# A change to a kernel

A Trainium2 kernel in Tile. Each change is traced through the code before it is run; then its result is given, and at the end why.

## The inputs

From the reference program:

~~~python
D_MODEL = 2048
BATCH = 1
SEQ = 256
DEPTH = 1
DILATED_GROUPS = ((128, 1), (512, 4), (2048, 16))
N_ATTN_GROUPS = len(DILATED_GROUPS)
HEADS_PER_GROUP = 4
HEAD_DIM = 128
N_ATTN_HEADS = N_ATTN_GROUPS * HEADS_PER_GROUP
QKV_W = N_ATTN_HEADS * HEAD_DIM
ATTN_OUT = HEADS_PER_GROUP * HEAD_DIM
REL_BUCKETS = 32
REL_MAX_DIST = 2048
D_INNER = 2 * D_MODEL
SSM_HEAD_DIM = 64
SSM_HEADS = D_INNER // SSM_HEAD_DIM
SSM_GROUPS = 8
HEADS_PER_SSM_GROUP = SSM_HEADS // SSM_GROUPS
D_STATE = 128
CONV_K = 4
CHUNK = 128
CONV_DIM = D_INNER + 2 * SSM_GROUPS * D_STATE
D_FF = ((8 * D_MODEL // 3 + 255) // 256) * 256
SPLITS = (QKV_W, QKV_W, QKV_W, D_INNER, CONV_DIM, SSM_HEADS, D_MODEL, D_MODEL)
N_IN = sum(SPLITS)
EPS = 1e-6
kernel_name = "hybrid_dilated_attn_ssd_gated_block"
_drawn_inputs = setup_inputs
def setup_inputs(seed: int = 0) -> dict:
    key = jax.random.key(seed)
    ks = jax.random.split(key, 24)
    f32 = jnp.float32
    def nrm(k, shape, s):
        return jax.random.normal(k, shape, f32) * s
    dt0 = jnp.exp(jax.random.uniform(ks[10], (DEPTH, SSM_HEADS), f32)
                  * (math.log(0.1) - math.log(0.001)) + math.log(0.001))
    return {
        "x": nrm(ks[0], (BATCH, SEQ, D_MODEL), 1.0),
        "c": nrm(ks[1], (BATCH, D_MODEL), 1.0),
        "rel_bias": nrm(ks[2], (REL_BUCKETS, N_ATTN_HEADS), 0.5),
        "norm1_w": 1.0 + nrm(ks[3], (DEPTH, D_MODEL), 0.05),
        "norm2_w": 1.0 + nrm(ks[4], (DEPTH, D_MODEL), 0.05),
        "w_mod": nrm(ks[5], (DEPTH, D_MODEL, 6 * D_MODEL), D_MODEL ** -0.5),
        "b_mod": nrm(ks[6], (DEPTH, 6 * D_MODEL), 0.01),
        "w_in": nrm(ks[7], (DEPTH, D_MODEL, N_IN), D_MODEL ** -0.5),
        "conv_w": nrm(ks[8], (DEPTH, CONV_K, CONV_DIM), CONV_K ** -0.5),
        "conv_b": nrm(ks[9], (DEPTH, CONV_DIM), 0.01),
        "dt_bias": dt0 + jnp.log(-jnp.expm1(-dt0)),
        "a_log": jnp.log(jax.random.uniform(ks[11], (DEPTH, SSM_HEADS), f32, 1.0, 16.0)),
        "d_skip": 1.0 + nrm(ks[12], (DEPTH, SSM_HEADS), 0.1),
        "ssm_norm_w": 1.0 + nrm(ks[13], (DEPTH, D_INNER), 0.05),
        "w_attn_proj": nrm(ks[14], (DEPTH, ATTN_OUT, D_MODEL), ATTN_OUT ** -0.5),
        "w_ssm_proj": nrm(ks[15], (DEPTH, D_INNER, D_MODEL), D_INNER ** -0.5),
        "w_out": nrm(ks[16], (DEPTH, D_MODEL, D_MODEL), D_MODEL ** -0.5),
        "w_ffn_in": nrm(ks[17], (DEPTH, D_MODEL, 2 * D_FF), D_MODEL ** -0.5),
        "w_ffn_out": nrm(ks[18], (DEPTH, D_FF, D_MODEL), D_FF ** -0.5),
        "final_norm_w": 1.0 + nrm(ks[19], (D_MODEL,), 0.05),
    }
def setup_inputs(seed=0):
    import zlib
    import numpy as np
    out = dict(_drawn_inputs(seed))
    spreads = {}
    factors = {'b_mod': 3.679, 'conv_b': 8.0, 'd_skip': 4.319, 'ssm_norm_w': 3.217}
    for name, (base, spread) in spreads.items():
        noise = np.random.default_rng([zlib.crc32(name.encode()), seed]).standard_normal(out[name].shape)
        drawn = base * np.exp(spread * noise) if base else spread * noise
        out[name] = __import__('jax').numpy.asarray(drawn.astype(out[name].dtype))
    for name, factor in factors.items():
        out[name] = (out[name] * factor).astype(out[name].dtype)
    return out
~~~

## The kernel

This version passes the check below. Parts that the changes do not touch are left out, as marked.

~~~python
import math
from contextlib import ExitStack
import numpy as np
import concourse.bass as bass
import concourse.tile as tile
from concourse import mybir
from concourse._compat import with_exitstack
F32 = mybir.dt.float32
FR = mybir.dt.float32r
AF = mybir.ActivationFunctionType
OP = mybir.AluOpType
AX = mybir.AxisListType
P = 128
D = 2048
S = 256
KT = D // P
DFF = 5632
DI = 4096
NH = 64
EPS = 1e-6
DILATIONS = (1, 4, 16)
REL_BUCKETS = 32
REL_MAX_DIST = 2048
NEG = -1.0e30
Q0, K0, V0, Z0, XS0, B0, C0, DT0, GA0, GS0 = (
    0, 1536, 3072, 4608, 8704, 12800, 13824, 14848, 14912, 16960)
NDIST = 384
def bucket_onehot():
    exact = REL_BUCKETS // 2
    oh = np.zeros((REL_BUCKETS + 1, len(DILATIONS), NDIST), np.float32)
    for g, dil in enumerate(DILATIONS):
        for i in range(NDIST):
# ... lines 33 to 44 left out
            oh[b, g, i] = 1.0
    return oh
class Stream:
    def __init__(self, emit_load, emit_split, emit_products):
        self.load, self.split, self.products = emit_load, emit_split, emit_products
        self.queue, self.tasks, self.it, self.credit = [], [], 0, 0.0
    def spawn(self, gen):
        t = {"gen": gen, "last": (-1, ""), "next": None, "banks": 0}
        self.tasks.append(t)
        self._advance(t, "")
        return t
    def _advance(self, t, kind):
        t["last"] = (self.it, kind)
        t["next"] = next(t["gen"], None)
        if t["next"] is None:
            self.tasks.remove(t)
    def finish(self, t):
        while t["next"] is not None:
            self._advance(t, t["next"][0])
    def vector_steps(self):
        for t in list(self.tasks):
            if t["next"] is None:
                continue
            kind, cost = t["next"][:2]
            if kind == "D" and t["last"][0] < self.it and self.credit > 0:
                self.credit -= cost
                t["banks"] = 0
                self._advance(t, "D")
    def tensor_steps(self):
        for t in list(self.tasks):
            if t["next"] is None or t["next"][0] != "P":
                continue
            banks = t["next"][1]
            if sum(o["banks"] for o in self.tasks) + banks > 3:
                continue
            if t["last"][0] < self.it or t["next"][2:]:
                t["banks"] += banks
                self._advance(t, "P")
                self.credit += 0.8
    def add(self, chunk):
        self.queue.append(chunk)
    def run(self, budget, until=0):
        while len(self.queue) > until:
            cur = self.queue.pop(0)
            if "parts" not in cur:
                cur["parts"] = self.split(cur)
            if cur["before"]:
                cur["before"]()
            if self.queue and "parts" not in self.queue[0]:
                self.queue[0]["parts"] = self.split(self.queue[0])
            self.it += 1
            self.credit = min(self.credit + budget * cur["time"] - cur["evac"], 3.0)
            self.vector_steps()
            self.products(cur)
            self.tensor_steps()
            if cur["after"]:
                cur["after"]()
# ... lines 102 to 107 left out
):
# ... lines 109 to 111 left out
     w_attn_proj, w_ssm_proj, w_out, w_ffn_in, w_ffn_out) = (
# ... lines 113 to 115 left out
    const = ctx.enter_context(tc.tile_pool(name="const", bufs=1))
    wraw = ctx.enter_context(tc.tile_pool(name="wraw", bufs=3))
    wsp = ctx.enter_context(tc.tile_pool(name="wsp", bufs=4))
    slots = ctx.enter_context(tc.tile_pool(name="slots", bufs=31))
    tmp = ctx.enter_context(tc.tile_pool(name="tmp", bufs=5))
    small = ctx.enter_context(tc.tile_pool(name="small", bufs=1))
    modp = ctx.enter_context(tc.tile_pool(name="modp", bufs=1))
    psA = ctx.enter_context(tc.tile_pool(name="psA", bufs=5, space=bass.MemoryType.PSUM))
    psB = ctx.enter_context(tc.tile_pool(name="psB", bufs=3, space=bass.MemoryType.PSUM))
    dram = ctx.enter_context(tc.tile_pool(name="dram", bufs=1, space=bass.MemoryType.DRAM))
    ctx.enter_context(tc.manual_schedule())
    uid = [0]
    def nm(s):
        uid[0] += 1
        return f"{s}{uid[0]}"
    def s4(a, b, dt=F32):
        return slots.tile([P, a, b], dt, tag="s", name=nm("s"), padded_shape=[P, a, 1024 // a])
    def t1(w=S):
        return tmp.tile([P, w], F32, tag="t", name=nm("t"), padded_shape=[P, S])
    def t2(w=512):
        return tmp.tile([P, w], F32, tag="w", bufs=3, name=nm("w"), padded_shape=[P, 512])
    def acc():
        return psA.tile([P, 512], F32, tag="a", name=nm("pa"))
    def misc():
        return psB.tile([P, 512], F32, tag="b", name=nm("pb"))
    V, A_, PE = nc.vector, nc.scalar, nc.tensor
    def flat(t):
        return t.rearrange("p a b -> p (a b)")
    ones = const.tile([P, P], F32, name="ones")
    ident = const.tile([P, P], F32, name="ident")
    flip = const.tile([P, P], F32, name="flip")
    triu = const.tile([P, P], F32, name="triu")
    later = const.tile([P, P], F32, name="later")
    epsb = const.tile([P, 1], F32, name="epsb")
    def rows(ap):
        return ap.rearrange("(r p) -> r p", p=P) if len(ap.shape) == 1 else ap.rearrange(
            "j (r p) -> (j r) p", p=P)
    def row_tile(eng, parts):
        r = t1(P)
        o = 0
        for ap, k in parts:
            eng.dma_start(r[o:o + k, :], rows(ap))
            o += k
        return r, o
    def columns(rt, name):
        r, n = rt
        ps = misc()
        PE.transpose(ps[:, :n], r[:n, :], ident[:n, :n])
        t = const.tile([P, n], F32, name=name)
        V.tensor_copy(t, ps[:, :n])
        return t
    r0 = row_tile(nc.sync, [(c, 16), (norm1_w, 16), (b_mod, 96)])
    xt = []
    for ci in range(2):
# ... lines 170 to 179 left out
    cs = const.tile([P, KT], F32, name="cs")
    ch = small.tile([P, KT], F32, name="ch")
    th = small.tile([P, KT], F32, name="th")
    V.tensor_scalar(ch, cT, 0.5, None, op0=OP.mult)
    A_.activation(th, ch, AF.Tanh)
    V.scalar_tensor_tensor(cs, th, 1.0, ch, op0=OP.add, op1=OP.mult)
# ... lines 186 to 191 left out
    def mod_load(sec, cb, kc):
        ws = []
        c0 = sec * D + cb * 512
        for i in range(2):
            w = s4(2, 512)
            r0 = kc * 512 + i * S
            nc.sync.dma_start(w, w_mod[r0:r0 + S, c0:c0 + 512].rearrange("(k p) n -> p k n", p=P))
            ws.append(w)
        return [ws[0][:, 0, :], ws[0][:, 1, :], ws[1][:, 0, :], ws[1][:, 1, :]]
    def mod_load1(sec, cb, kc):
        w = wraw.tile([P, 4, 512], F32, tag="raw", name=nm("wm"))
        c0 = sec * D + cb * 512
        nc.sync.dma_start(w, w_mod[kc * 512:(kc + 1) * 512, c0:c0 + 512].rearrange(
            "(k p) n -> p k n", p=P))
        return [w[:, k, :] for k in range(4)]
    def mod_block(ws, kc, a, kts=None):
        for k in range(4):
            kk = kts[k] if kts else kc * 4 + k
            d = a[:, kk % 2, :]
            if kc == 0 and k < 2:
                V.tensor_scalar(d, ws[k], cs[:, kk:kk + 1], None, op0=OP.mult)
            else:
                V.scalar_tensor_tensor(d, ws[k], cs[:, kk:kk + 1], d, op0=OP.mult, op1=OP.add)
    def mod_sum(a, sec, cb, dst):
        ps = misc()
        for j in range(4):
            for i in range(2):
                PE.matmul(ps[:, j:j + 1], a[:, i, j * P:(j + 1) * P], ones[:, 0:1],
                          start=(i == 0), stop=(i == 1))
        o = cb * 4
        return ps, dst[:, o:o + 4], bmT[:, sec * 16 + o:sec * 16 + o + 4]
    mods = {}
    for name in ("sh1", "sc1", "g1", "sh2", "sc2", "g2"):
        mods[name] = const.tile([P, KT], F32, name=name)
    sh1, sc1, g1, sh2, sc2, g2 = mods.values()
    def rstd_of(ss, n, w):
        r = small.tile([P, w], F32, tag="rs", bufs=4, name=nm("rs"))
        A_.activation(r, ss, AF.Sqrt, bias=epsb, scale=1.0 / n)
        r2 = small.tile([P, w], F32, tag="rr", bufs=4, name=nm("rr"))
        V.reciprocal(r2, r)
        return r2
    def act_of(tiles):
        return lambda kt: tiles[kt // 2][:, kt % 2, :]
    def split_affine(dst, src, s, b):
        A_.activation(dst[:, :S], src, AF.Identity, scale=s, bias=b)
        t = t1()
        V.tensor_scalar(t, src, s, b, op0=OP.mult, op1=OP.add)
        V.tensor_tensor(dst[:, S:], t, dst[:, :S], op=OP.subtract)
    def load_chunk(ch):
        ncol = ch["ncol"]
        raw = wraw.tile([P, 4, ncol], F32, tag="raw", name=nm("w"), padded_shape=[P, 4, 512])
        nc.sync.dma_start(raw, ch["w"][ch["r0"]:ch["r0"] + 512, ch["c0"]:ch["c0"] + ncol].rearrange(
            "(k p) n -> p k n", p=P))
        return raw
    def split_chunk(ch):
        raw = load_chunk(ch)
        got = []
        for k in (0, 2):
            hi = wsp.tile([P, 2, ch["ncol"]], FR, tag="hi", name=nm("hi"), padded_shape=[P, 2, 512])
            A_.copy(hi, raw[:, k:k + 2, :])
            lo = wsp.tile([P, 2, ch["ncol"]], FR, tag="lo", name=nm("lo"), padded_shape=[P, 2, 512])
            V.tensor_tensor(lo, raw[:, k:k + 2, :], hi, op=OP.subtract)
            got += [(hi[:, i, :], lo[:, i, :]) for i in range(2)]
        return got
    def products(ch):
        if ch["accs"] is None:
            ch["accs"] = ch["group"].setdefault("accs", ch["alloc"]())
        accs, parts, act, k0, last = ch["accs"], ch["parts"], ch["act"], ch["k0"], ch["last"]
        if ch["kind"] == "cm":
            for n in range(4):
                for k in range(4):
# ... lines 263 to 265 left out
                    PE.matmul(accs[n], hi[:, n * P:(n + 1) * P], a, start=(kk == 0), stop=False,
                              skip_group_check=True)
                    PE.matmul(accs[n][:, :S], lo[:, n * P:(n + 1) * P], a[:, :S], start=False,
                              stop=(kk == last), skip_group_check=True)
                if k0 + 3 == last:
                    ch["evacf"](n, accs[n])
        elif ch["kind"] == "cm1":
            for n in range(4):
                o = accs[n]
                for k in range(4):
                    kk = k0 + k
                    hi, lo = parts[k]
                    a = act(kk)
                    w1, w2 = hi[:, n * P:(n + 1) * P], lo[:, n * P:(n + 1) * P]
                    PE.matmul(o, w1, a[:, :S], start=(kk == 0 and n % 2 == 0), stop=False,
                              skip_group_check=True)
                    PE.matmul(o, w1, a[:, S:], start=False, stop=False, skip_group_check=True)
                    PE.matmul(o, w2, a[:, :S], start=False, stop=(kk == last), skip_group_check=True)
                if k0 + 3 == last:
                    ch["evacf"](n, o)
        else:
            for ci in range(2):
                o = accs[ci][:, :ch["ncol"]]
                for k in range(4):
                    kk = k0 + k
                    hi, lo = parts[k]
                    a = act(kk)
# ... lines 293 to 298 left out
    st = Stream(load_chunk, split_chunk, products)
    def chunk(kind, w, r0, c0, kc, nk, act, evac, group, cost=0.0, ncol=512, before=None, after=None,
              alloc=None):
        if alloc is None:
            alloc = lambda: [acc() for _ in range(4 if kind[:2] == "cm" else 2)]
        lastc = kc == nk // 4 - 1
        return dict(kind=kind, w=w, r0=r0 + kc * 512, c0=c0, k0=kc * 4, last=nk - 1, act=act,
                    evacf=evac, group=group, ncol=ncol, accs=None, alloc=alloc, before=before,
                    after=after if lastc else None, evac=cost if lastc else 0.0,
                    time=ncol / 512)
    def gemm(kind, w, r0, c0, nk, act, evac, cost=1.4, ncol=512, before=None, after=None):
        group = {}
        for kc in range(nk // 4):
            ch = chunk(kind, w, r0, c0, kc, nk, act, evac, group, cost, ncol,
                       (before or {}).get(kc), after)
            ch["accs"] = None
            ch["alloc"] = (lambda ch=ch: group.get("accs") or [
                acc() for _ in range(4 if kind == "cm" else 2)])
            st.add(ch)
    def evac_sum(dst, ps, scale=None):
        t = t1()
        if scale is None:
            A_.copy(t, ps[:, :S])
            V.tensor_tensor(dst, ps[:, S:], t, op=OP.add)
        else:
            A_.activation(t, ps[:, :S], AF.Copy, scale=scale)
            V.scalar_tensor_tensor(dst, ps[:, S:], scale, t, op0=OP.mult, op1=OP.add)
    xnT = [s4(4, S) for _ in range(4)]
    ssx = small.tile([P, 2], F32, name="ssx")
    for ci in range(2):
        sq = xnT[2 * ci:2 * ci + 2]
        p2 = small.tile([P, 2], F32, tag="p2", bufs=2, name=nm("p2"))
# ... lines 331 to 334 left out
    for ci in range(2):
# ... lines 336 to 338 left out
        ps = misc()
# ... lines 340 to 346 left out
    hact = act_of(hx)
    qT, kT, vt = [s4(4, S) for _ in range(2)] + [None], [s4(4, S), None, None], [None] * 3
    first = [(qT[0], Q0), (kT[0], K0), (qT[1], Q0 + 512)]
    fbank = [psA.tile([P, 512], F32, tag="a", name=nm("fb")) for _ in range(5)] + [misc()]
    groups = [{} for _ in first]
    def first_chunks(cb):
        for f, (t, c0) in enumerate(first):
            st.add(chunk("cm1", w_in, 0, c0, cb, KT, hact,
                         lambda n, ps, t=t: A_.copy(t[:, n, :], ps), groups[f],
                         alloc=lambda f=f: [fbank[2 * f + n // 2][:, (n % 2) * S:(n % 2 + 1) * S]
                                            for n in range(4)]))
    for cb in range(4):
        asc = modp.tile([P, 2, 512], F32, tag="ma", name=nm("ma"))
        ash = s4(2, 512)
# ... lines 361 to 374 left out
        ps = misc()
# ... lines 376 to 394 left out
    vec = {}
    def vectors():
        rt = [row_tile(nc.gpsimd, [(conv_w[0:2], 96)]), row_tile(nc.gpsimd, [(conv_w[2:4], 96)]),
              row_tile(nc.gpsimd, [(conv_b, 48), (norm2_w, 16), (ssm_norm_w, 32)])]
        d2 = small.tile([2, 32], F32, name="d2")
        nc.gpsimd.dma_start(d2, d_skip.rearrange("(t j) -> j t", j=2))
        e2 = small.tile([2, P], F32, name="e2")
        nc.gpsimd.affine_select(e2.rearrange("p (j f) -> p j f", j=2), ones[:2, :].rearrange(
            "p (j f) -> p j f", j=2), pattern=[[1, 2], [0, 64]], compare_op=OP.is_equal, fill=0.0,
            base=0, channel_multiplier=-1)
        yield "D", 0.0
        yield "D", 0.0
        ps = []
        for r, n in rt:
            yield "P", 1
            p = misc()
            PE.transpose(p[:, :n], r[:n, :], ident[:n, :n])
            yield "D", 0.2
            t = const.tile([P, n], F32, name=nm("v"))
            m = n if n == 96 and len(ps) < 2 else 48
            V.tensor_scalar(t[:, :m], p[:, :m], 0.5, None, op0=OP.mult)
            if m < n:
                V.tensor_copy(t[:, m:n], p[:, m:n])
            ps.append(t)
        vec["cw"] = [ps[0][:, :48], ps[0][:, 48:], ps[1][:, :48], ps[1][:, 48:]]
        vec["cb"], vec["n2"], vec["ns"] = ps[2][:, :48], ps[2][:, 48:64], ps[2][:, 64:96]
        yield "P", 1
        p = misc()
        PE.matmul(p[:, :32], e2, d2, start=True, stop=True)
        yield "D", 0.2
        vec["d"] = const.tile([P, 32], F32, name="dcol")
        V.tensor_copy(vec["d"], p[:, :32])
    bias = [None] * 3
    fd = dram.tile([4, 3, NDIST], F32, name="fd")
    def biases():
        tab = small.tile([REL_BUCKETS + 1, 12], F32, name="tab")
        V.memset(tab[REL_BUCKETS:REL_BUCKETS + 1, :], NEG)
        nc.gpsimd.dma_start(tab[:REL_BUCKETS, :], rel_bias)
        ohs = []
        for g in range(3):
            oh = t2(NDIST)[:REL_BUCKETS + 1]
            nc.gpsimd.dma_start(oh, onehot[:, g, :])
            ohs.append(oh)
        yield "D", 0.0
        for g in range(3):
            yield "P", 1
            ps = misc()
            PE.matmul(ps[:4, :NDIST], tab[:, g * 4:(g + 1) * 4], ohs[g], start=True, stop=True)
            yield "D", 0.4
            V.tensor_copy(ohs[g][:4], ps[:4, :NDIST])
            nc.gpsimd.dma_start(fd[:, g, :], ohs[g][:4])
        yield "D", 0.0
        trs = []
        for g in range(3):
            tr = s4(4, S)
            f0 = fd[:, g, :]
            nc.gpsimd.dma_start(tr, bass.AP(tensor=f0.tensor, offset=f0.offset,
                                            ap=[[1, P], [3 * NDIST, 4], [1, S]]))
            trs.append(tr)
        yield "D", 0.0
        for g in range(3):
            bias[g] = s4(4, S)
            for i in range(2):
                yield "P", 1
                ps = misc()
                PE.matmul(ps, flip, flat(trs[g][:, 2 * i:2 * i + 2, :]), start=True, stop=True)
                yield "D", 0.1
                A_.copy(flat(bias[g][:, 2 * i:2 * i + 2, :]), ps)
    def mod_task(secs):
        for sec, dst in secs:
            for cb in range(4):
                a = modp.tile([P, 2, 512], F32, tag="ma", name=nm("ma"))
                for kc in range(4):
                    yield "D", 2.7
                    mod_block(mod_load1(sec, cb, kc), kc, a)
                    yield "D", 0.0
                yield "P", 1
                ps, d, b = mod_sum(a, sec, cb, dst)
                yield "D", 0.1
                V.tensor_tensor(d, ps[:, :4], b, op=OP.add)
    def rows_of(col, dst):
        for cb in range(4):
# ... lines 477 to 486 left out
            yield "D", 0.1
            A_.copy(dst[-1][:, cb % 2, :], ps)
    dtx = const.tile([P, 2, NH], F32, name="dtx")
    nac = const.tile([P, 2, NH], F32, name="nac")
    w2 = const.tile([P, NH], F32, name="w2")
    dtb = t1(NH)
    nc.gpsimd.dma_start(dtb, dt_bias[None, :].to_broadcast([P, NH]))
    negA = small.tile([P, NH], F32, name="negA")
    nc.gpsimd.dma_start(negA, a_log[None, :].to_broadcast([P, NH]))
    acd = dram.tile([NH, S], F32, name="acd")
    def dt_evac(ci, ps):
        V.tensor_tensor(dtx[:, ci, :], ps, dtb, op=OP.add)
    def dt_task():
        sm = lambda: small.tile([P, 2, NH], F32, tag="sm", bufs=3, name=nm("sm"))
        av, ev, pl = sm(), sm(), sm()
        yield "D", 0.2
        A_.activation(negA, negA, AF.Exp)
        V.scalar_tensor_tensor(av, dtx, -1.0, dtx, op0=OP.mult, op1=OP.max)
        A_.activation(ev, av, AF.Exp, scale=-1.0)
        yield "D", 2.3
        V.tensor_scalar(av, ev, 2.0, None, op0=OP.add)
        V.reciprocal(av, av)
        V.tensor_tensor(ev, ev, av, op=OP.mult)
        V.tensor_tensor(av, ev, ev, op=OP.mult)
        V.tensor_scalar(pl, av, 1.0 / 17, 1.0 / 15, op0=OP.mult, op1=OP.add)
        yield "D", 2.5
        for k in (13, 11, 9, 7, 5, 3, 1):
            V.tensor_tensor(pl, pl, av, op=OP.mult)
            V.tensor_scalar(pl, pl, 1.0 / k, None, op0=OP.add)
        V.scalar_tensor_tensor(pl, pl, 2.0, ev, op0=OP.mult, op1=OP.mult)
        V.scalar_tensor_tensor(dtx, dtx, 0.0, pl, op0=OP.max, op1=OP.add)
        dta = av
        for ci in range(2):
            V.scalar_tensor_tensor(dta[:, ci, :], dtx[:, ci, :], -1.0, negA, op0=OP.mult, op1=OP.mult)
        yield "P", 1
        pa, pb = misc(), misc()
        for ci in range(2):
            PE.matmul(pa[:, ci * NH:(ci + 1) * NH], triu, dta[:, ci, :], start=True, stop=True)
        PE.matmul(pa[:, 2 * NH:3 * NH], later, dta[:, 0, :], start=True, stop=True)
        for ci in range(2):
            PE.matmul(pb[:NH, ci * P:(ci + 1) * P], dta[:, ci, :], triu, start=True, stop=True)
        yield "D", 0.8
        V.tensor_scalar(flat(nac), pa[:, :2 * NH], -1.0, None, op0=OP.mult)
        A_.activation(pl[:, 0, :], pa[:, 2 * NH:3 * NH], AF.Exp)
        V.tensor_tensor(w2, dtx[:, 0, :], pl[:, 0, :], op=OP.mult)
        acs = t1()[:NH]
        V.tensor_copy(acs, pb[:NH, :S])
        nc.gpsimd.dma_start(acd, acs)
    scale = 1.0 / math.sqrt(P)
    at = [None, None]
    def attention():
        for i in range(2):
            at[i] = s4(2, 512, FR)
        pieces = [(0, (0, 1, 2)), (1, (0, 1)), (1, (2,))]
        for h in range(4):
            yield "P", 3, True
            lps = []
            for ci, gs in pieces:
                nk = (ci + 1) * P
                ps = misc()
                for i, g in enumerate(gs):
                    PE.matmul(ps[:, i * nk:(i + 1) * nk], qT[g][:, h, ci * P:(ci + 1) * P],
                              kT[g][:, h, :nk], start=True, stop=True)
                lps.append(ps)
            yield "D", 3.2
            lg = [s4(3, S) for _ in range(2)]
            for (ci, gs), ps in zip(pieces, lps):
                nk = (ci + 1) * P
                for i, g in enumerate(gs):
                    V.scalar_tensor_tensor(lg[ci][:, g, :nk], ps[:, i * nk:(i + 1) * nk], scale,
                                           bias[g][:, h, S - nk:], op0=OP.mult, op1=OP.add)
            sme = []
            for ci in range(2):
                L = lg[ci][:, :3, :(ci + 1) * P]
                mx = small.tile([P, 1], F32, name=nm("mx"), tag="mx", bufs=4)
                V.tensor_reduce(mx, L, op=OP.max, axis=AX.XY)
                V.tensor_scalar(mx, mx, -1.0, None, op0=OP.mult)
                s_ = small.tile([P, 1], F32, name=nm("sm_"), tag="sme", bufs=4)
# ... lines 565 to 567 left out
            for ci in range(2):
                L = lg[ci][:, :3, :(ci + 1) * P]
# ... lines 570 to 573 left out
            for ci, gs in pieces:
                nk = (ci + 1) * P
                ps = misc()
                for i, g in enumerate(gs):
                    for kt in range(ci + 1):
                        PE.transpose(ps[:, i * nk + kt * P:i * nk + (kt + 1) * P],
                                     lg[ci][:, g, kt * P:(kt + 1) * P], ident)
                tps.append(ps)
            yield "D", 0.1
            pT = [s4(3, S) for _ in range(2)]
            for (ci, gs), ps in zip(pieces, tps):
                nk = (ci + 1) * P
                A_.copy(pT[ci][:, gs[0]:gs[0] + len(gs), :nk],
                        ps[:, :len(gs) * nk].rearrange("p (a b) -> p a b", b=nk))
            yield "P", 1, True
# ... lines 589 to 597 left out
            yield "D", 0.4
            dst = at[h // 2][:, h % 2, :]
            A_.copy(dst[:, :S], aT[:, :S])
            V.tensor_tensor(dst[:, S:], aT[:, :S], dst[:, :S], op=OP.subtract)
    def conv_taps(u, a, ct, ns):
        for n in ns:
            for j in (2, 1, 0):
                d = 3 - j
                V.scalar_tensor_tensor(a[:, n, d:], u[:, n, :S - d], vec["cw"][j][:, ct + n:ct + n + 1],
                                       a[:, n, d:], op0=OP.mult, op1=OP.add)
    def conv_first(u, a, ct):
        for n in range(4):
            A_.activation(a[:, n, :], u[:, n, :], AF.Identity, scale=vec["cw"][3][:, ct + n:ct + n + 1],
                          bias=vec["cb"][:, ct + n:ct + n + 1])
    def conv_task(u, a, ct):
        yield "D", 0.1
        conv_first(u, a, ct)
        for ns in ((0, 1), (2, 3)):
            yield "D", 2.0
            conv_taps(u, a, ct, ns)
        yield "D", 0.1
        A_.activation(u, a, AF.Tanh)
        yield "D", 1.1
        V.scalar_tensor_tensor(a, u, 1.0, a, op0=OP.add, op1=OP.mult)
    def silu_task(z):
        t = s4(4, S)
        yield "D", 0.1
        A_.activation(t, z, AF.Tanh)
        yield "D", 1.1
        V.scalar_tensor_tensor(z, t, 1.0, z, op0=OP.add, op1=OP.mult)
    triu_b = triu[:, None, :].to_broadcast([P, 2, P])
    ys = [None] * 8
    def ssd(g, u, BT, CT, zz, zready):
        a = s4(4, S)
        ct0, h0 = g * 4, g * 8
        ES = s4(2, 512)
        E, stt = ES[:, 0, :].rearrange("p (a b) -> p a b", a=4), ES[:, 1, :]
        R = []
        def load_r(i):
            r = s4(4, S)
            src = acd[h0 + i * 4:h0 + i * 4 + 4, :]
            nc.gpsimd.dma_start(r, bass.AP(tensor=src.tensor, offset=src.offset,
                                         ap=[[0, P], [S, 4], [1, S]]))
            R.append(r)
            for j in range(2):
                A_.activation(E[j * 64:(j + 1) * 64, 2 * i:2 * i + 2, :],
                              R[i][j * 64:(j + 1) * 64, j::2, P:], AF.Exp)
        def seg(i):
            for h in range(4):
                hh = h0 + i * 4 + h
                for ci in range(2):
                    v = R[i][:, h, ci * P:(ci + 1) * P]
                    V.tensor_scalar(v, v, nac[:, ci, hh:hh + 1], 0.0, op0=OP.add, op1=OP.min)
        yield "D", 1.1
        conv_first(u, a, ct0)
        load_r(0)
        seg(0)
        yield "D", 2.0
        A_.activation(R[0], R[0], AF.Exp)
        conv_taps(u, a, ct0, (0, 1))
        yield "D", 2.0
        conv_taps(u, a, ct0, (2, 3))
        yield "D", 1.1
        A_.activation(u, a, AF.Tanh)
        load_r(1)
        seg(1)
        yield "D", 1.1
        A_.activation(R[1], R[1], AF.Exp)
        V.scalar_tensor_tensor(a, u, 1.0, a, op0=OP.add, op1=OP.mult)
        xsT = a
        def turn(ci):
            ps = misc()
            for ct in range(4):
                PE.transpose(ps[:, ct * P:(ct + 1) * P], xsT[:, ct, ci * P:(ci + 1) * P], ident)
            return ps.rearrange("p (h q) -> p h q", h=8)
        def per_head(v):
            return v[:, :, None].to_broadcast([P, 8, 64])
        def heads(v):
            return v.rearrange("p (h q) -> p h q", h=8)
        yield "P", 2, True
        pc = misc()
        for ci in range(2):
# ... lines 680 to 684 left out
        bc = t2(S + P)
        cbm, bt = bc[:, :S], bc[:, S:]
# ... lines 687 to 694 left out
        ps = misc()
        PE.matmul(ps, bt, xd2, start=True, stop=True)
        px = turn(1)
        yield "D", 1.8
        A_.copy(stt, ps)
        V.tensor_tensor(heads(xdt[:, 1, :]), px, per_head(dtx[:, 1, h0:h0 + 8]), op=OP.mult)
        def weigh(i):
            V.tensor_tensor(R[i], R[i], cbm[:, None, :].to_broadcast([P, 4, S]), op=OP.mult)
        def diag(i):
            ps = misc()
            for k in range(2):
                ct = 2 * i + k
                for j in range(2):
                    for ci in range(2):
                        PE.matmul(ps[j * 64:(j + 1) * 64, k * S + ci * P:k * S + (ci + 1) * P],
                                  xdt[:, ci, (2 * ct + j) * 64:(2 * ct + j + 1) * 64],
                                  R[i][:, 2 * k + j, ci * P:(ci + 1) * P], start=True, stop=True)
            return ps
        y = s4(4, S)
        def skip(i, ps):
            for k in range(2):
                ct = 2 * i + k
                V.scalar_tensor_tensor(y[:, ct, :], xsT[:, ct, :], vec["d"][:, ct0 + ct:ct0 + ct + 1],
                                       ps[:, k * S:(k + 1) * S], op0=OP.mult, op1=OP.add)
# ... lines 719 to 736 left out
        V.tensor_tensor(y, y, zz, op=OP.mult)
# ... lines 738 to 742 left out
        ps = misc()
        for ci in range(2):
# ... lines 745 to 749 left out
        for ci in range(2):
            V.tensor_scalar(dg[:, ci * P:(ci + 1) * P], ident, rs[:, ci:ci + 1], None, op0=OP.mult)
        yield "P", 1, True
        ps = misc()
# ... lines 754 to 757 left out
    BUDGET = 2.7
    spawn, finish = st.spawn, st.finish
    def sum_to(t, s=None):
        return lambda n, ps: evac_sum(t[:, n, :], ps, s)
    tk = {}
    tk["vec"] = spawn(vectors())
    tk["bias"] = spawn(biases())
    for lst, g, c0 in ((kT, 1, K0 + 512), (qT, 2, Q0 + 1024), (kT, 2, K0 + 1024)):
        lst[g] = s4(4, S)
        gemm("cm", w_in, 0, c0, KT, hact, sum_to(lst[g]))
        st.run(BUDGET, 2)
    tk["mod"] = spawn(mod_task(((2, g1), (3, sh2), (4, sc2), (5, g2))))
    gemm("tm", w_in, 0, DT0, KT, hact, dt_evac, ncol=NH,
         after=lambda: tk.__setitem__("dt", spawn(dt_task())))
    for g in range(3):
        vt[g] = s4(2, 512)
        gemm("tm", w_in, 0, V0 + g * 512, KT, hact,
             lambda ci, ps, t=vt[g]: A_.copy(t[:, ci, :], ps), cost=0.0)
    def start_attention():
        finish(tk["bias"])
        tk["att"] = spawn(attention())
    st.queue[-1]["after"] = start_attention
    st.run(BUDGET, 2)
    bc = {}
    for half in range(2):
        def start_conv(k, c0):
            finish(tk["vec"])
            a = s4(4, S)
            bc[k + "o"] = a
            tk[k] = spawn(conv_task(bc[k + "u"], a, (c0 - XS0) // P + half * 4))
        for k, c0 in (("B", B0), ("C", C0)):
            u = s4(4, S)
            bc[k + "u"] = u
            gemm("cm", w_in, 0, c0 + half * 512, KT, hact, sum_to(u),
                 after=lambda k=k, c0=c0: start_conv(k, c0))
            st.run(BUDGET, 2)
        for gg in range(4):
            g = half * 4 + gg
            u, zz, zready = s4(4, S), s4(4, S), []
            def start_ssd(g=g, gg=gg, u=u, zz=zz, zready=zready):
                finish(tk["B"])
                finish(tk["C"])
                finish(tk["dt"])
                finish(tk["att"])
                tk["y", g] = spawn(ssd(g, u, bc["Bo"][:, gg, :], bc["Co"][:, gg, :], zz, zready))
            gemm("cm", w_in, 0, XS0 + g * 512, KT, hact, sum_to(u), after=start_ssd)
            gemm("cm", w_in, 0, Z0 + g * 512, KT, hact, sum_to(zz, 0.5),
                 after=lambda zz=zz, zready=zready: zready.append(spawn(silu_task(zz))))
            st.run(BUDGET, 2)
    yt = [None] * 16
    def split_y(g):
        for i in range(2):
            t = s4(2, 512, FR)
            for k in range(2):
                ct = 2 * i + k
                nw = vec["ns"][:, g * 4 + ct:g * 4 + ct + 1]
                A_.activation(t[:, k, :S], ys[g][:, ct, :], AF.Copy, scale=nw)
                V.scalar_tensor_tensor(t[:, k, S:], ys[g][:, ct, :], nw, t[:, k, :S].bitcast(F32),
                                       op0=OP.mult, op1=OP.subtract)
            yt[2 * g + i] = t
    def split_task(gs):
        for g in gs:
            while g == 4 and not hdone:
                yield "W", 0.0
            yield "D", 1.4
            split_y(g)
# ... lines 824 to 826 left out
        for b, c0 in enumerate((GS0, GA0)):
            t = s4(4, S)
            def tanh_task(t):
                yield "D", 0.1
                A_.activation(t, t, AF.Tanh)
# ... lines 832 to 841 left out
    def merge_task(gs, ga, ts):
        yield "D", 1.1
        V.tensor_tensor(gs, gs, ga, op=OP.add)
        for i in range(2):
            A_.activation(ts[i][:, :, :S], gs[:, 2 * i:2 * i + 2, :], AF.Copy, scale=0.5)
        yield "D", 1.2
        for i in range(2):
            V.scalar_tensor_tensor(ts[i][:, :, S:], gs[:, 2 * i:2 * i + 2, :], 0.5,
                                   ts[i][:, :, :S].bitcast(F32), op0=OP.mult, op1=OP.subtract)
    for n4 in range(4):
        gs, ga = gates[0][n4], gates[1][n4]
        def proj_evac(t):
            def f(n, ps):
                u = t1()
                evac_sum(u, ps)
                V.scalar_tensor_tensor(t[:, n, :], t[:, n, :], 1.0, u, op0=OP.add, op1=OP.mult)
            return f
        before = None
        if n4 == 0:
            def split_until(g):
                while yt[2 * min(g, 7) + 1] is None:
                    st._advance(tk["split"], "D")
            before = {k: (lambda k=k: (hdone.append(1), split_until(k + 2))) for k in range(8)}
        gemm("cm", w_ssm_proj, 0, n4 * 512, DI // P, yact, proj_evac(gs), cost=2.8, before=before)
        def start_merge(gs=gs, ga=ga, n4=n4):
            ts = [s4(2, 512, FR) for _ in range(2)]
            mt.extend(ts)
            tk["m", n4] = spawn(merge_task(gs, ga, ts))
        gemm("cm", w_attn_proj, 0, n4 * 512, 4, aact, proj_evac(ga), cost=2.8,
             before={0: lambda: finish(tk["att"])}, after=start_merge)
        st.run(BUDGET, 2)
    mact = lambda kt: mt[kt // 2][:, kt % 2, :]
    x1, x1T, g1b = [], [], []
    ss1 = small.tile([P, 2, 4], F32, name="ss1")
# ... lines 876 to 888 left out
    def start_g1():
        finish(tk["mod"])
        tk["g1b"] = spawn(rows_of(g1, g1b))
# ... lines 892 to 895 left out
        def out_evac(ci, ps, t=t, n4=n4):
            if n4 == 0 and ci == 0:
                finish(tk["g1b"])
            u = t2()
            V.tensor_tensor(u, ps, g1b[n4 // 2][:, n4 % 2, :], op=OP.mult)
            V.tensor_tensor(t[:, ci, :], t[:, ci, :], u, op=OP.add)
            A_.activation(u, t[:, ci, :], AF.Square, accum_out=ss1[:, ci, n4:n4 + 1])
        before = {3: (lambda n4=n4: finish(tk["m", 3]))} if n4 == 0 else {}
# ... lines 904 to 908 left out
    def total(ss):
        s = small.tile([P, 2], F32, tag="tot", name=nm("tot"))
        V.tensor_reduce(s, ss, op=OP.add, axis=AX.X)
        return rstd_of(s, D, 2)
    h2 = [None] * 8
    rb = {}
    def norm2():
# ... lines 916 to 920 left out
        for ci in range(2):
            V.tensor_scalar(dg[:, ci * P:(ci + 1) * P], ident, r1[:, ci:ci + 1], None, op0=OP.mult)
        ps = misc()
        PE.matmul(ps[:, :S], ones, dg, start=True, stop=True)
        R = t1()
        V.tensor_copy(R, ps[:, :S])
        rb["r"] = R
    def make_h2(n4):
        if n4 == 0:
            norm2()
        V.tensor_tensor(x1T[n4], x1T[n4], rb["r"][:, None, :].to_broadcast([P, 4, S]), op=OP.mult)
        for i in range(2):
            t = s4(2, 512, FR)
            for k in range(2):
                j = 2 * i + k
                kt = n4 * 4 + j
                split_affine(t[:, k, :], x1T[n4][:, j, :], sc2[:, kt:kt + 1], sh2[:, kt:kt + 1])
            h2[n4 * 2 + i] = t
    h2act = act_of(h2)
    g2b, fwb = [], []
    ss2 = small.tile([P, 2, 4], F32, name="ss2")
    def up_task(u, gt, gk, ts):
        finish(gk)
        yield "D", 1.1
        V.tensor_tensor(u, u, gt, op=OP.mult)
        for i in range(2):
            A_.copy(ts[i][:, :, :S], u[:, 2 * i:2 * i + 2, :])
        yield "D", 1.2
        for i in range(2):
            V.tensor_tensor(ts[i][:, :, S:], u[:, 2 * i:2 * i + 2, :], ts[i][:, :, :S], op=OP.subtract)
    def load_fwb():
        for i in range(2):
            t = s4(2, 512)
            fwb.append(t)
            nc.gpsimd.dma_start(flat(t), final_norm_w[None, i * 1024:(i + 1) * 1024].to_broadcast([P, 1024]))
    j0 = 0
    for part, nj in enumerate((6, 5)):
        ft, ups = [], []
        for j in range(j0, j0 + nj):
            gt, u = s4(4, S), s4(4, S)
            before = {0: lambda: (make_h2(0), make_h2(1)), 1: lambda: make_h2(2),
                      2: lambda: make_h2(3)} if j == 0 else None
            gk = []
            gemm("cm", w_ffn_in, 0, j * 512, KT, h2act, sum_to(gt, 0.5), before=before,
                 after=lambda gt=gt, gk=gk: gk.append(spawn(silu_task(gt))))
            def start_up(u=u, gt=gt, gk=gk, ft=ft, ups=ups):
                ts = [s4(2, 512, FR) for _ in range(2)]
                ft.extend(ts)
                ups.append(spawn(up_task(u, gt, gk[0], ts)))
            gemm("cm", w_ffn_in, 0, DFF + j * 512, KT, h2act, sum_to(u), after=start_up)
            st.run(BUDGET, 2)
            if part == 0 and j == 4:
# ... lines 973 to 975 left out
            def down_evac(ci, ps, n4=n4, part=part):
                t = x1[n4]
                u = t2()
                V.tensor_tensor(u, ps, g2b[n4 // 2][:, n4 % 2, :], op=OP.mult)
                V.tensor_tensor(t[:, ci, :], t[:, ci, :], u, op=OP.add)
                if part == 1:
                    A_.activation(u, t[:, ci, :], AF.Square, accum_out=ss2[:, ci, n4:n4 + 1])
            def scale_task(n4=n4):
                yield "D", 1.2
                t = x1[n4]
                V.tensor_tensor(t, t, fwb[n4 // 2][:, n4 % 2, None, :].rearrange(
                    "p a b -> p a b").to_broadcast([P, 2, 512]), op=OP.mult)
# ... lines 988 to 1007 left out
_INS = ['x', 'c', 'rel_bias', 'norm1_w', 'norm2_w', 'w_mod', 'b_mod', 'w_in', 'conv_w', 'conv_b',
        'dt_bias', 'a_log', 'd_skip', 'ssm_norm_w', 'w_attn_proj', 'w_ssm_proj', 'w_out',
        'w_ffn_in', 'w_ffn_out', 'final_norm_w']
def kernel(**inputs):
# ... lines 1012 to 1017 left out
    for name, a in ins.items():
        arrays[f"in_{name}_dram"] = a
        args.append(nc.dram_tensor(f"in_{name}_dram", a.shape, mybir.dt.from_np(a.dtype),
                                   kind="ExternalInput").ap())
    args.append(nc.dram_tensor("out_0_dram", (1, S, D), F32, kind="ExternalOutput").ap())
# ... lines 1023 to 1027 left out
~~~

## The check

Each version is built for the chip and then run in the instruction-level simulator with its race detector on. The run must end, and the outputs must be finite and agree with the reference within bounds. A version can fail by a data race, a semaphore race, a deadlock, NaN or inf, wrong values, a read of memory that it has not written, or a refusal by the build. The simulator fills memory that was never written with NaN and refuses most reads of bytes that still belong to an earlier tile. Tile gives a tile its slot at its first write; tiles of one tag take their slots in the order in which the code first writes them, while other ready work may be reordered; a deadlock over slots is found when the kernel is built. The race detector takes semaphore waits and drains, with what follows from them, as order. Queue order serves between TensorE's matmuls and transposes, except in the row-tile case below; on another engine it does not order a compute instruction's write after an earlier compute instruction's read, whatever the distance. It also counts as data races, when nothing orders them, two engines on one PSUM bank and 32-partition quadrant, reads included; two matmuls from different row tiles of one tiling mode into one bank and quadrant; and two Pool instructions in which different Q7 cores both read or both write the same 16 partitions, the cores being counted from each operand's start partition. A wait on an engine's compute instruction covers its earlier compute instructions. Most reads of SBUF or PSUM bytes last written under another tensor's name are refused, padding included.

## Change 1, to the kernel above

~~~diff
--- before.py
+++ after.py
@@ -48,9 +48,10 @@
     def __init__(self, emit_load, emit_split, emit_products):
         self.load, self.split, self.products = emit_load, emit_split, emit_products
         self.queue, self.tasks, self.it, self.credit = [], [], 0, 0.0
-    def spawn(self, gen):
-        t = {"gen": gen, "last": (-1, ""), "next": None, "banks": 0}
+    def spawn(self, gen, rank=1):
+        t = {"rank": rank, "gen": gen, "last": (-1, ""), "next": None, "banks": 0}
         self.tasks.append(t)
+        self.tasks.sort(key=lambda o: o["rank"])
         self._advance(t, "")
         return t
     def _advance(self, t, kind):
@@ -133,7 +134,7 @@
     def t1(w=S):
         return tmp.tile([P, w], F32, tag="t", name=nm("t"), padded_shape=[P, S])
     def t2(w=512):
-        return tmp.tile([P, w], F32, tag="w", bufs=3, name=nm("w"), padded_shape=[P, 512])
+        return tmp.tile([P, w], F32, tag="w", bufs=4, name=nm("w"), padded_shape=[P, 512])
     def acc():
         return psA.tile([P, 512], F32, tag="a", name=nm("pa"))
     def misc():
@@ -271,7 +272,7 @@
                     ch["evacf"](n, accs[n])
         elif ch["kind"] == "cm1":
             for n in range(4):
-                o = accs[n]
+                o = accs[n // 2][:, (n % 2) * S:(n % 2 + 1) * S]
                 for k in range(4):
                     kk = k0 + k
                     hi, lo = parts[k]
@@ -281,8 +282,8 @@
                               skip_group_check=True)
                     PE.matmul(o, w1, a[:, S:], start=False, stop=False, skip_group_check=True)
                     PE.matmul(o, w2, a[:, :S], start=False, stop=(kk == last), skip_group_check=True)
-                if k0 + 3 == last:
-                    ch["evacf"](n, o)
+                if k0 + 3 == last and n % 2:
+                    ch["evacf"](n // 2, accs[n // 2])
         else:
             for ci in range(2):
                 o = accs[ci][:, :ch["ncol"]]
@@ -315,6 +316,14 @@
             ch["alloc"] = (lambda ch=ch: group.get("accs") or [
                 acc() for _ in range(4 if kind == "cm" else 2)])
             st.add(ch)
+    def pair_to(t, scale=None):
+        def f(b, ps):
+            d = flat(t[:, 2 * b:2 * b + 2, :])
+            if scale is None:
+                A_.copy(d, ps)
+            else:
+                A_.activation(d, ps, AF.Copy, scale=scale)
+        return f
     def evac_sum(dst, ps, scale=None):
         t = t1()
         if scale is None:
@@ -352,9 +361,7 @@
     def first_chunks(cb):
         for f, (t, c0) in enumerate(first):
             st.add(chunk("cm1", w_in, 0, c0, cb, KT, hact,
-                         lambda n, ps, t=t: A_.copy(t[:, n, :], ps), groups[f],
-                         alloc=lambda f=f: [fbank[2 * f + n // 2][:, (n % 2) * S:(n % 2 + 1) * S]
-                                            for n in range(4)]))
+                         pair_to(t), groups[f], alloc=lambda f=f: fbank[2 * f:2 * f + 2]))
     for cb in range(4):
         asc = modp.tile([P, 2, 512], F32, tag="ma", name=nm("ma"))
         ash = s4(2, 512)
@@ -487,7 +494,7 @@
             yield "D", 0.1
             A_.copy(dst[-1][:, cb % 2, :], ps)
     dtx = const.tile([P, 2, NH], F32, name="dtx")
-    nac = const.tile([P, 2, NH], F32, name="nac")
+    acm = const.tile([P, 2, NH], F32, name="acm")
     w2 = const.tile([P, NH], F32, name="w2")
     dtb = t1(NH)
     nc.gpsimd.dma_start(dtb, dt_bias[None, :].to_broadcast([P, NH]))
@@ -526,7 +533,7 @@
         for ci in range(2):
             PE.matmul(pb[:NH, ci * P:(ci + 1) * P], dta[:, ci, :], triu, start=True, stop=True)
         yield "D", 0.8
-        V.tensor_scalar(flat(nac), pa[:, :2 * NH], -1.0, None, op0=OP.mult)
+        V.tensor_copy(flat(acm), pa[:, :2 * NH])
         A_.activation(pl[:, 0, :], pa[:, 2 * NH:3 * NH], AF.Exp)
         V.tensor_tensor(w2, dtx[:, 0, :], pl[:, 0, :], op=OP.mult)
         acs = t1()[:NH]
@@ -534,11 +541,10 @@
         nc.gpsimd.dma_start(acd, acs)
     scale = 1.0 / math.sqrt(P)
     at = [None, None]
-    def attention():
-        for i in range(2):
-            at[i] = s4(2, 512, FR)
+    def attention(half):
+        at[half] = s4(2, 512, FR)
         pieces = [(0, (0, 1, 2)), (1, (0, 1)), (1, (2,))]
-        for h in range(4):
+        for h in (2 * half, 2 * half + 1):
             yield "P", 3, True
             lps = []
             for ci, gs in pieces:
@@ -549,7 +555,7 @@
                               kT[g][:, h, :nk], start=True, stop=True)
                 lps.append(ps)
             yield "D", 3.2
-            lg = [s4(3, S) for _ in range(2)]
+            lg = [t2(3 * P).rearrange("p (a b) -> p a b", a=3), s4(3, S)]
             for (ci, gs), ps in zip(pieces, lps):
                 nk = (ci + 1) * P
                 for i, g in enumerate(gs):
@@ -580,7 +586,7 @@
                                      lg[ci][:, g, kt * P:(kt + 1) * P], ident)
                 tps.append(ps)
             yield "D", 0.1
-            pT = [s4(3, S) for _ in range(2)]
+            pT = [t2(3 * P).rearrange("p (a b) -> p a b", a=3), s4(3, S)]
             for (ci, gs), ps in zip(pieces, tps):
                 nk = (ci + 1) * P
                 A_.copy(pT[ci][:, gs[0]:gs[0] + len(gs), :nk],
@@ -600,9 +606,9 @@
             A_.copy(dst[:, :S], aT[:, :S])
             V.tensor_tensor(dst[:, S:], aT[:, :S], dst[:, :S], op=OP.subtract)
     def conv_taps(u, a, ct, ns):
-        for n in ns:
-            for j in (2, 1, 0):
-                d = 3 - j
+        for j in (2, 1, 0):
+            d = 3 - j
+            for n in ns:
                 V.scalar_tensor_tensor(a[:, n, d:], u[:, n, :S - d], vec["cw"][j][:, ct + n:ct + n + 1],
                                        a[:, n, d:], op0=OP.mult, op1=OP.add)
     def conv_first(u, a, ct):
@@ -633,38 +639,36 @@
         ES = s4(2, 512)
         E, stt = ES[:, 0, :].rearrange("p (a b) -> p a b", a=4), ES[:, 1, :]
         R = []
-        def load_r(i):
+        def decays(i):
             r = s4(4, S)
             src = acd[h0 + i * 4:h0 + i * 4 + 4, :]
             nc.gpsimd.dma_start(r, bass.AP(tensor=src.tensor, offset=src.offset,
-                                         ap=[[0, P], [S, 4], [1, S]]))
+                                           ap=[[0, P], [S, 4], [1, S]]))
             R.append(r)
             for j in range(2):
                 A_.activation(E[j * 64:(j + 1) * 64, 2 * i:2 * i + 2, :],
-                              R[i][j * 64:(j + 1) * 64, j::2, P:], AF.Exp)
-        def seg(i):
+                              r[j * 64:(j + 1) * 64, j::2, P:], AF.Exp)
             for h in range(4):
-                hh = h0 + i * 4 + h
                 for ci in range(2):
-                    v = R[i][:, h, ci * P:(ci + 1) * P]
-                    V.tensor_scalar(v, v, nac[:, ci, hh:hh + 1], 0.0, op0=OP.add, op1=OP.min)
-        yield "D", 1.1
+                    v = r[:, h, ci * P:(ci + 1) * P]
+                    hh = h0 + i * 4 + h
+                    A_.activation(v, v, AF.Relu, bias=acm[:, ci, hh:hh + 1], scale=-1.0)
+            A_.activation(r, r, AF.Exp, scale=-1.0)
+        yield "D", 0.1
         conv_first(u, a, ct0)
-        load_r(0)
-        seg(0)
         yield "D", 2.0
-        A_.activation(R[0], R[0], AF.Exp)
         conv_taps(u, a, ct0, (0, 1))
+        decays(0)
         yield "D", 2.0
         conv_taps(u, a, ct0, (2, 3))
+        decays(1)
+        yield "D", 0.1
+        A_.activation(u, a, AF.Tanh)
         yield "D", 1.1
-        A_.activation(u, a, AF.Tanh)
-        load_r(1)
-        seg(1)
-        yield "D", 1.1
-        A_.activation(R[1], R[1], AF.Exp)
         V.scalar_tensor_tensor(a, u, 1.0, a, op0=OP.add, op1=OP.mult)
         xsT = a
+        for k in ("B", "C"):
+            finish(tk[k])
         def turn(ci):
             ps = misc()
             for ct in range(4):
@@ -762,48 +766,59 @@
     tk = {}
     tk["vec"] = spawn(vectors())
     tk["bias"] = spawn(biases())
-    for lst, g, c0 in ((kT, 1, K0 + 512), (qT, 2, Q0 + 1024), (kT, 2, K0 + 1024)):
+    bc = {}
+    def q_or_k(lst, g, c0):
         lst[g] = s4(4, S)
-        gemm("cm", w_in, 0, c0, KT, hact, sum_to(lst[g]))
+        gemm("cm", w_in, 0, c0 + g * 512, KT, hact, sum_to(lst[g]))
         st.run(BUDGET, 2)
-    tk["mod"] = spawn(mod_task(((2, g1), (3, sh2), (4, sc2), (5, g2))))
+    def b_and_c(half):
+        def start_conv(k, c0, u):
+            finish(tk["vec"])
+            a = s4(4, S)
+            bc[k, half] = a
+            tk[k] = spawn(conv_task(u, a, (c0 - XS0) // P + half * 4), 0)
+        for k, c0 in (("B", B0), ("C", C0)):
+            u = s4(4, S)
+            gemm("cm1", w_in, 0, c0 + half * 512, KT, hact, pair_to(u), cost=0.0,
+                 after=lambda k=k, c0=c0, u=u: start_conv(k, c0, u))
+            st.run(BUDGET, 2)
+    def x_and_z(g, order="xz"):
+        u, zz, zready = s4(4, S), s4(4, S), []
+        half, gg = g // 4, g % 4
+        def start_ssd():
+            finish(tk["dt"])
+            finish(tk["att0"])
+            finish(tk["att1"])
+            tk["y", g] = spawn(ssd(g, u, bc["B", half][:, gg, :], bc["C", half][:, gg, :], zz, zready))
+        for o in order:
+            if o == "x":
+                gemm("cm1", w_in, 0, XS0 + g * 512, KT, hact, pair_to(u), cost=0.0, after=start_ssd)
+            else:
+                gemm("cm1", w_in, 0, Z0 + g * 512, KT, hact, pair_to(zz, 0.5), cost=0.0,
+                     after=lambda: zready.append(spawn(silu_task(zz))))
+            st.run(BUDGET, 2)
+    tk["mod"] = spawn(mod_task(((2, g1), (3, sh2), (4, sc2), (5, g2))), 9)
+    q_or_k(kT, 1, K0)
+    b_and_c(0)
     gemm("tm", w_in, 0, DT0, KT, hact, dt_evac, ncol=NH,
          after=lambda: tk.__setitem__("dt", spawn(dt_task())))
+    q_or_k(qT, 2, Q0)
+    q_or_k(kT, 2, K0)
     for g in range(3):
         vt[g] = s4(2, 512)
         gemm("tm", w_in, 0, V0 + g * 512, KT, hact,
              lambda ci, ps, t=vt[g]: A_.copy(t[:, ci, :], ps), cost=0.0)
     def start_attention():
         finish(tk["bias"])
-        tk["att"] = spawn(attention())
+        for i in range(2):
+            tk[f"att{i}"] = spawn(attention(i), 0)
     st.queue[-1]["after"] = start_attention
     st.run(BUDGET, 2)
-    bc = {}
-    for half in range(2):
-        def start_conv(k, c0):
-            finish(tk["vec"])
-            a = s4(4, S)
-            bc[k + "o"] = a
-            tk[k] = spawn(conv_task(bc[k + "u"], a, (c0 - XS0) // P + half * 4))
-        for k, c0 in (("B", B0), ("C", C0)):
-            u = s4(4, S)
-            bc[k + "u"] = u
-            gemm("cm", w_in, 0, c0 + half * 512, KT, hact, sum_to(u),
-                 after=lambda k=k, c0=c0: start_conv(k, c0))
-            st.run(BUDGET, 2)
-        for gg in range(4):
-            g = half * 4 + gg
-            u, zz, zready = s4(4, S), s4(4, S), []
-            def start_ssd(g=g, gg=gg, u=u, zz=zz, zready=zready):
-                finish(tk["B"])
-                finish(tk["C"])
-                finish(tk["dt"])
-                finish(tk["att"])
-                tk["y", g] = spawn(ssd(g, u, bc["Bo"][:, gg, :], bc["Co"][:, gg, :], zz, zready))
-            gemm("cm", w_in, 0, XS0 + g * 512, KT, hact, sum_to(u), after=start_ssd)
-            gemm("cm", w_in, 0, Z0 + g * 512, KT, hact, sum_to(zz, 0.5),
-                 after=lambda zz=zz, zready=zready: zready.append(spawn(silu_task(zz))))
-            st.run(BUDGET, 2)
+    x_and_z(0, "zx")
+    for g in range(1, 8):
+        if g == 4:
+            b_and_c(1)
+        x_and_z(g)
     yt = [None] * 16
     def split_y(g):
         for i in range(2):
@@ -868,7 +883,7 @@
             mt.extend(ts)
             tk["m", n4] = spawn(merge_task(gs, ga, ts))
         gemm("cm", w_attn_proj, 0, n4 * 512, 4, aact, proj_evac(ga), cost=2.8,
-             before={0: lambda: finish(tk["att"])}, after=start_merge)
+             before={0: lambda: (finish(tk["att0"]), finish(tk["att1"]))}, after=start_merge)
         st.run(BUDGET, 2)
     mact = lambda kt: mt[kt // 2][:, kt % 2, :]
     x1, x1T, g1b = [], [], []
@@ -939,6 +954,9 @@
     h2act = act_of(h2)
     g2b, fwb = [], []
     ss2 = small.tile([P, 2, 4], F32, name="ss2")
+    def gate_task(t):
+        yield "D", 0.1
+        A_.activation(t, t, AF.Silu)
     def up_task(u, gt, gk, ts):
         finish(gk)
         yield "D", 1.1
@@ -961,8 +979,8 @@
             before = {0: lambda: (make_h2(0), make_h2(1)), 1: lambda: make_h2(2),
                       2: lambda: make_h2(3)} if j == 0 else None
             gk = []
-            gemm("cm", w_ffn_in, 0, j * 512, KT, h2act, sum_to(gt, 0.5), before=before,
-                 after=lambda gt=gt, gk=gk: gk.append(spawn(silu_task(gt))))
+            gemm("cm", w_ffn_in, 0, j * 512, KT, h2act, sum_to(gt), before=before,
+                 after=lambda gt=gt, gk=gk: gk.append(spawn(gate_task(gt))))
             def start_up(u=u, gt=gt, gk=gk, ft=ft, ups=ups):
                 ts = [s4(2, 512, FR) for _ in range(2)]
                 ft.extend(ts)
~~~

### Trace

1. Hunks in order.
- `spawn` takes a rank and sorts `tasks`.
- `t2`, tag "w", goes from 3 to 4 buffers.
- `cm1` slices whole-bank `accs` and evacuates once per bank.
- `pair_to` copies a bank [128,512] into two rows of a slot tile; `first_chunks` uses it.
- `nac` becomes `acm`, sign kept.
- `attention` splits into two halves; `lg[0]` and `pT[0]` move from tag "s" to tag "w".
- `conv_taps` swaps loops.
- `ssd`: `decays` replaces `load_r`/`seg`, and B and C are finished inside.
- The driver reorders gemms; B, C, X and Z use `cm1`.
- `finish` covers `att0` and `att1`; the FFN gate uses `Silu`.

2. `cm1` accumulation. Does the odd half start clean? Chunk 0: n=0, kk=0 has `start` true on columns 0..255 of `accs[0]`. The Trainium skill's PSUM page states that this clears the bits of the whole 2 KiB bank. Then n=1, kk=0, with `start` false, finds columns 256..511 clear and overwrites. `start` needs kk == 0, which n=0 meets only once, so n=0 never issues another start. n=2 starts `accs[1]`. Middle chunk, kk=4..7: no start, all add. Last chunk, kk=12..15: `ch["evacf"](n // 2, accs[n // 2])` runs at n=1 and n=3, after both halves. Every column was written.

3. Allocation. `gemm` yields `4 if kind == "cm" else 2`, so `cm1` gets two banks of psA's five; `group.get("accs")` returns the same list for later chunks. For the first chunks, `fbank[2 * f:2 * f + 2]` over six tiles gives pairs 0-1, 2-3, 4-5. Each is a [128,512] tile, as `pair_to` needs: `flat(t[:, 2 * b:2 * b + 2, :])` is 2×256 = 512. ACT may read PSUM and write SBUF. Shapes and engine agree.

4. Column addresses. `q_or_k(kT, 1, K0)` reads K0+512; `qT, 2` reads Q0+1024; `kT, 2` reads K0+1024. These match the removed tuple. Z keeps 0.5 through `AF.Copy, scale=scale`. X, B and C are unscaled, as before.

5. Decay sign. Old: min(r − acs_s, 0), then Exp. New: `AF.Relu, bias=acm, scale=-1.0` gives max(acs_s − r, 0), and Exp with scale −1 gives exp(min(r − acs_s, 0)). Equal. E must read raw r: both E activations are issued before the in-place Relu, and Tile records that write-after-read and the DMA before it. `acm` is written in `dt_task`, and `finish(tk["dt"])` precedes the spawn of `ssd`. ACT's bias is a [128,1] SBUF operand, which is allowed.

6. `conv_taps`. For each n the order j=2,1,0 remains; different n touch different rows. The same sums result.

7. Can `finish(tk["B"])` inside `ssd` meet the wrong half? `tk["B"]` is replaced at the end of half 1's B gemm. Half 0's conv was spawned before DT, Q2, K2 and three V gemms: about 24 chunks, with rank 0 and five D steps. It has ended on any reasonable credit. For g=4, B and C `after` hooks precede X's in the FIFO, so `bc["B", 1]` exists. `vec["cw"]` exists because `start_conv` finishes `vec`.

8. Re-entry. `finish` inside a generator advances another generator; `vector_steps` walks a copy and skips `next is None`. Sorting during a walk changes only the original list. No step runs twice.

9. Tag "w". `lg[0]` is 3×128 = 384 floats of 512; [:, g, :128] covers all three rows, so `L` and the transposes read only written floats. `lg[0]` is read last by the transposes issued before `pT[0]` is written, so each half needs one or two buffers; two halves fit four. `biases` holds three but is finished in `start_attention`; `ssd`'s `bc` comes after both halves end.

10. SBUF space, near the limit, in bytes. wraw 3×8192 = 24576; wsp 8×4096 = 32768; slots 31×4096 = 126976; tmp 5×1024 + 4×2048 = 13312; modp one tag 4096: 201728. Printed const: five 512s, epsb 32, a 128-column tile 512, cs 64, six mods 384, vectors 1152, dcol 128, dtx and acm 1024, w2 256: 6112. Printed small comes to about 3.3 KB. Sum about 211.2 KB against 224 − 16 KiB, about 208 KiB (about 212,800). The printed tiles fit by under 2 KiB; small tiles on left-out lines are not countable.

11. Slots, tag "s", 31. At attention: hx 8, q/k/v 9, bias 3, B and C results 2, at 2, two halves' `lg[1]`/`pT[1]` about 2, zz, silu temporary, u: 29. Even one extra per half gives 31. In `ssd`, R and ES are now first written one or two steps later than before, which lowers pressure. `gate_task` drops one slot tile. At g=4, hx 8, four B/C tiles plus old results 2, at 2, four ys give 20, leaving room for one full `ssd` of about nine. An overlapped one depends on left-out lines.

12. psB, three banks. Could `finish(tk["att0"])` in `start_ssd` ask for banks that `att1` holds? Attention is spawned at the end of the last V chunk; Z0 and X0 give eight iterations. `tensor_steps` keeps the counted sum at 3, and att0 comes first, so it takes banks first. By hand with four D steps a head, iteration 8 leaves att0 in its last one-bank step and att1 also holding one; finishing att0 only evacuates. att1 then needs three banks. That is safe unless `mod` holds one at that very moment, which happens about one iteration in ten or more, as its P follows eight D steps at rank 9. Part of `attention` is left out, so this count is approximate.

13. `dt_task` takes two banks under "P", 1; its evacuation is the next D step, before the next products, so it does not wait behind a blocked matmul.

14. FFN gate. Old: z = 0.5g, z(tanh z + 1) = silu(g). New: `sum_to(gt)` gives g and `AF.Silu` gives silu(g). The Trainium skill's ScalarE page lists Silu as a function. `up_task` still calls `finish(gk)` before reading gt.

15. Weighing. Arithmetic, addresses, start flags and first writes all close. What remains is bank and slot timing at the forced finishes, and the thin SBUF margin; neither shows a certain failure. The riskiest new access is the odd half of each `cm1` bank, written with no start of its own; `start=(kk == 0 and n % 2 == 0)`, with n=0 ahead of n=1, closes it. The forecast is a pass.

Verdict before the run: it passes the check (chance of passing: 70 in 100).

### Result

The version passed the check.

## Why change 1 passed

A near version produced NaN or inf:

~~~text
NonfiniteError: dt.float32@s614_4051_set+512:[[1024, 128], [1, 128]]_acted has 1874 nonfinite elements, 11.43798828125%
~~~

From that version to this one:

~~~diff
--- before.py
+++ after.py
@@ -495,5 +495,5 @@
             A_.copy(dst[-1][:, cb % 2, :], ps)
     dtx = const.tile([P, 2, NH], F32, name="dtx")
-    nac = const.tile([P, 2, NH], F32, name="nac")
+    acm = const.tile([P, 2, NH], F32, name="acm")
     w2 = const.tile([P, NH], F32, name="w2")
     dtb = t1(NH)
@@ -534,5 +534,5 @@
             PE.matmul(pb[:NH, ci * P:(ci + 1) * P], dta[:, ci, :], triu, start=True, stop=True)
         yield "D", 0.8
-        V.tensor_scalar(flat(nac), pa[:, :2 * NH], -1.0, None, op0=OP.mult)
+        V.tensor_copy(flat(acm), pa[:, :2 * NH])
         A_.activation(pl[:, 0, :], pa[:, 2 * NH:3 * NH], AF.Exp)
         V.tensor_tensor(w2, dtx[:, 0, :], pl[:, 0, :], op=OP.mult)
@@ -652,5 +652,7 @@
                 for ci in range(2):
                     v = r[:, h, ci * P:(ci + 1) * P]
-                    A_.activation(v, v, AF.Exp, bias=nac[:, ci, h0 + i * 4 + h:h0 + i * 4 + h + 1])
+                    hh = h0 + i * 4 + h
+                    A_.activation(v, v, AF.Relu, bias=acm[:, ci, hh:hh + 1], scale=-1.0)
+            A_.activation(r, r, AF.Exp, scale=-1.0)
         yield "D", 0.1
         conv_first(u, a, ct0)
@@ -702,6 +704,5 @@
         V.tensor_tensor(heads(xdt[:, 1, :]), px, per_head(dtx[:, 1, h0:h0 + 8]), op=OP.mult)
         def weigh(i):
-            V.scalar_tensor_tensor(R[i], R[i], 1.0, cbm[:, None, :].to_broadcast([P, 4, S]),
-                                   op0=OP.min, op1=OP.mult)
+            V.tensor_tensor(R[i], R[i], cbm[:, None, :].to_broadcast([P, 4, S]), op=OP.mult)
         def diag(i):
             ps = misc()
~~~

The easiest place to break was the decay factor in `decays`. Each `r` holds the running sum at time t. `dta` is minus `dtx` times `negA`, so that sum falls, and for pairs with t before s the difference r − acm is positive and can be large.

The passing lines clamp before the exponential: `AF.Relu, bias=acm[:, ci, hh:hh + 1], scale=-1.0` gives max(acm − r, 0), then `A_.activation(r, r, AF.Exp, scale=-1.0)` cannot exceed 1. The copy into `acm` keeps the sign that this needs. This equals the removed `V.tensor_scalar(... op0=OP.add, op1=OP.min)` followed by `AF.Exp`.

The near version applied `AF.Exp, bias=nac[...]` to the raw difference and clamped only later, with `op0=OP.min` against 1.0 in `weigh`. Its message names an activation output, `_acted`, of pattern `[[1024, 128], [1, 128]]`: a 128×128 block with row step 4×256, as `v` is. 1874 of 16384 is the printed 11.43798828125%. Overflow to inf is the likely kind; the message says only nonfinite. The later minimum did not help: the check's text lists NaN or inf as a failure, and the message was raised on this intermediate activation output. `weigh` can drop its minimum because R is already at most 1.

On a chip. No chip run of this version is shown, and a pass in the simulator leaves that open.

The trace in hindsight. The forecast was right. Step 5 decided it: it derives exp(min(r − acs_s, 0)), though it does not name overflow as the danger, and step 15 ranks the `cm1` bank half as riskier.

Step 11 is false: "R and ES are now first written one or two steps later". ES and `R[0]` move one step later, from the first D block to the second; `R[1]` moves earlier, from the fourth to the third.

Step 13 overclaims "before the next products": `vector_steps` also needs `self.credit > 0`.

The pass settles, for the simulator, the doubts over SBUF space, slots and psB banks. Steps 10, 11 and 12 rested partly on left-out lines; step 12's bank timing was a guess.

To carry over. When a masked decay exponential is moved or re-signed, check that its argument is clamped before the Exp, since a minimum applied afterwards leaves the intermediate nonfinite and this check refuses that.
